# A change to a kernel

A Trainium2 kernel in Tile for eight cores. Each change is traced through the code before it is run; then its result is given, and at the end why.

## The inputs

From the reference program:

~~~python
D_MODEL = 1024
BATCH = 1
SEQ = 256
DEPTH = 2
N_MOD = 6
CONV_CH = 512
CONV_WIDTH = 31
N_HEADS = 8
HEAD_DIM = 64
ATTN_W = N_HEADS * HEAD_DIM
IDX_HEADS = 8
IDX_DIM = 32
TOPK_MAX = 256
Q_BLOCK = 128
ROPE_THETA = 10000.0
INDEX_SCALE = (IDX_DIM ** -0.5) * (IDX_HEADS ** -0.5)
N_BRANCH = 2
N_GROUPS = 4
EXPERTS_PER_GROUP = 8
N_EXPERTS = N_GROUPS * EXPERTS_PER_GROUP
TOP_K_INNER = 2
D_EXPERT = 256
EPS = 1e-6
IN_SIZES = (CONV_CH, CONV_CH, ATTN_W, HEAD_DIM, HEAD_DIM, IDX_HEADS * IDX_DIM, IDX_DIM, IDX_HEADS, N_BRANCH * D_MODEL)
N_IN = 2 * CONV_CH + ATTN_W + 2 * HEAD_DIM + IDX_HEADS * IDX_DIM + IDX_DIM + IDX_HEADS + N_BRANCH * D_MODEL
kernel_name = "hybrid_conformer_dsa_hmoe_adaln"
_drawn_inputs = setup_float32
def setup_float32(seed: int = 0) -> dict:
    key = jax.random.key(0)
    ks = jax.random.split(key, 32)
    f32 = jnp.float32
    def nrm(k, shape, scale):
        return jax.random.normal(k, shape, f32) * scale
    D = D_MODEL
    return {
        "x": nrm(ks[0], (BATCH, SEQ, D), 1.0),
        "c": nrm(ks[1], (BATCH, D), 1.0),
        "w_ada": nrm(ks[2], (DEPTH, D, N_MOD * D), 0.5 * D ** -0.5),
        "b_ada": nrm(ks[3], (DEPTH, N_MOD * D), 0.02),
        "g_norm1": 1.0 + nrm(ks[4], (DEPTH, D), 0.02),
        "w_in": nrm(ks[5], (DEPTH, D, N_IN), D ** -0.5),
        "q_norm_g": 1.0 + nrm(ks[6], (DEPTH, HEAD_DIM), 0.02),
        "k_norm_g": 1.0 + nrm(ks[7], (DEPTH, HEAD_DIM), 0.02),
        "conv_w": nrm(ks[8], (DEPTH, CONV_WIDTH, CONV_CH), CONV_WIDTH ** -0.5),
        "conv_b": nrm(ks[9], (DEPTH, CONV_CH), 0.02),
        "conv_ln_g": 1.0 + nrm(ks[10], (DEPTH, CONV_CH), 0.02),
        "conv_ln_b": nrm(ks[11], (DEPTH, CONV_CH), 0.02),
        "w_conv_out": nrm(ks[12], (DEPTH, CONV_CH, D), CONV_CH ** -0.5),
        "b_conv_out": nrm(ks[13], (DEPTH, D), 0.02),
        "w_attn_out": nrm(ks[14], (DEPTH, ATTN_W, D), ATTN_W ** -0.5),
        "w_out": nrm(ks[15], (DEPTH, D, D), D ** -0.5),
        "g_norm2": 1.0 + nrm(ks[16], (DEPTH, D), 0.02),
        "w_group": nrm(ks[17], (DEPTH, D, N_GROUPS), D ** -0.5),
        "b_group": nrm(ks[18], (DEPTH, N_GROUPS), 0.01),
        "w_router": nrm(ks[19], (DEPTH, D, N_EXPERTS), D ** -0.5),
        "b_router": nrm(ks[20], (DEPTH, N_EXPERTS), 0.01),
        "w_gate": nrm(ks[21], (DEPTH, N_EXPERTS, D, D_EXPERT), D ** -0.5),
        "w_up": nrm(ks[22], (DEPTH, N_EXPERTS, D, D_EXPERT), D ** -0.5),
        "w_down": nrm(ks[23], (DEPTH, N_EXPERTS, D_EXPERT, D), D_EXPERT ** -0.5),
    }
def setup_float32(seed=0):
    import zlib
    import numpy as np
    out = dict(_drawn_inputs(seed))
    spreads = {}
    factors = {'g_norm1': 5.105,
     'q_norm_g': 8.0,
     'k_norm_g': 8.0,
     'conv_b': 6.818,
     'conv_ln_g': 5.895,
     'conv_ln_b': 8.0,
     'b_conv_out': 8.0,
     'g_norm2': 3.167,
     'b_group': 8.0,
     'b_router': 6.659}
    for name, (base, spread) in spreads.items():
        noise = np.random.default_rng([zlib.crc32(name.encode()), seed]).standard_normal(out[name].shape)
        drawn = base * np.exp(spread * noise) if base else spread * noise
        out[name] = __import__('jax').numpy.asarray(drawn.astype(out[name].dtype))
    for name, factor in factors.items():
        out[name] = (out[name] * factor).astype(out[name].dtype)
    return out
def setup_inputs():
    return {k: jnp.asarray(v).astype(jnp.bfloat16) for k, v in setup_float32(0).items()}
~~~

## The kernel

This version passes the check below. Parts that the changes do not touch are left out, as marked.

~~~python
import numpy as np
import concourse.bass as bass
from concourse import mybir
F32 = mybir.dt.float32
BF = mybir.dt.bfloat16
F16 = mybir.dt.float16
I32 = mybir.dt.int32
AF = mybir.ActivationFunctionType
ALU = mybir.AluOpType
AX = mybir.AxisListType
G8 = [list(range(8))]
ALL = ("core_a", "core_b", "hbm")
BIG = 1e30
REPL = -3e38
EPS = 1e-6
# ... lines 16 to 30 left out
def _tables():
# ... lines 32 to 48 left out
    ident = np.eye(128, dtype=np.float32)
# ... lines 50 to 64 left out
    own = np.stack([c64, s64, c32, s32], 1).reshape(128, 4, 8, 32).transpose(2, 0, 1, 3).copy()
# ... lines 66 to 75 left out
def kernel(tc, ins, outs):
    nc = tc.nc
    V, S, PE, GP, SP = nc.vector, nc.scalar, nc.tensor, nc.gpsimd, nc.sync
# ... lines 79 to 85 left out
    with ExitStack() as es:
        cst = es.enter_context(tc.sbuf_pool(name="cst", bufs=1))
# ... lines 88 to 95 left out
            def tile(self, shape, dt, name=None, tag=None, bufs=None):
                n = int(np.prod(shape[1:])) * (4 if dt == F32 else 2)
                if tag is None or tag in self.keep or n < 128:
                    return pool_a.tile(shape, dt, name=name, tag=tag or name, bufs=bufs or 1)
                cls, nb = (("r1k", 8) if n <= 1024 else ("r2k", 5) if n <= 2048 else ("r4k", 3) if n <= 4096 else ("r8k", 2))
                return pool_a.tile(shape, dt, name=name, tag=cls, bufs=nb)
        pool_a = act
        act = Act()
        def pt(shape, dt=F32, name="pst"):
            return ps.tile(shape, dt, name=name, tag="ps")
        def warm(n):
            t = pt([128, 2, 128], name="warm")
            for _ in range(n):
                PE.matmul(t[:], lhsT=identb, rhs=identb.unsqueeze(1).broadcast_to([128, 2, 128]), start=True, stop=True)
        after = [None]
        def ld(out, in_):
            d = SP.dma_start(out=out, in_=in_)
            if after[0] is not None:
                tc.add_manual_dep(d.ins, after[0].ins.name, mybir.DependencyInfo(mybir.DependencyClass.Sync, mybir.DependencyReason.DATA), reason="load window")
            return d
        crow = cst.tile([8, 128], BF, name="crow")
        SP.dma_start(out=crow[:], in_=ins["c"][0, :].rearrange("(r p) -> r p", p=128))
        cb = cst.tile([128, cb_np.shape[1]], BF, name="cb")
        SP.dma_start(out=cb[:, 0:128], in_=cb_d[:, 0:128])
        identb = cb[:, 0:128]
        rep = cb[0:32, 128:256]
        tri = cb[:, 256:384]
        iota = cb[:, 384:448]
        w_ada = {}
        def load_ada(l, pieces=range(4)):
            if l not in w_ada:
                w_ada[l] = wp1.tile([128, 8, 768], BF, name="w_ada", tag="w_ada")
            for hh in pieces:
                ld(w_ada[l][:, 2 * hh:2 * hh + 2, :], ins["w_ada"][l, 256 * hh:256 * hh + 256, :].rearrange("(c p) n -> p c n", p=128))
        xrow = cst.tile([32, 1024], BF, name="xrow", tag="xrow")
        rows1 = cst.tile([48, 128], BF, name="rows1")
        rows2 = cst.tile([94, 128], BF, name="rows2")
        r2 = rows2[:].rearrange("r (a p) -> r a p", a=2)
        load_ada(0, [0])
        ld(xrow[:], ins["x"][0, :, :])
        ld(rows1[32:44, :], ins["b_ada"][:, :].rearrange("l (r p) -> (l r) p", p=128))
        load_ada(0, [1])
        ld(rows1[0:16, :], ins["g_norm1"][:, :].rearrange("l (r p) -> (l r) p", p=128))
        ld(rows1[16:32, :], ins["g_norm2"][:, :].rearrange("l (r p) -> (l r) p", p=128))
        load_ada(0, [2])
        ld(rows1[44:48, :].rearrange("l (a p) -> l a p", a=2)[0:2], ins["q_norm_g"][:, :].unsqueeze(1).broadcast_to([2, 2, 64]))
        ld(rows1[46:48, :].rearrange("l (a p) -> l a p", a=2), ins["k_norm_g"][:, :].unsqueeze(1).broadcast_to([2, 2, 64]))
        load_ada(0, [3])
        ld(r2[32:94], ins["conv_w"][:, :, :].rearrange("l r p -> (l r) p").unsqueeze(1).broadcast_to([62, 2, 64]))
        ld(r2[0:16], ins["conv_ln_g"][:, :].rearrange("l (r p) -> (l r) p", p=64).unsqueeze(1).broadcast_to([16, 2, 64]))
        ld(r2[16:32], ins["conv_ln_b"][:, :].rearrange("l (r p) -> (l r) p", p=64).unsqueeze(1).broadcast_to([16, 2, 64]))
        cf = cst.tile([128, cf_np.shape[1]], F32, name="cf")
        idf = cst.tile([128, 128], F32, name="idf")
        V.tensor_copy(out=idf[:], in_=identb)
        id2 = cst.tile([128, 64], BF, name="id2")
        V.tensor_tensor(out=id2[:], in0=cb[:, 0:64], in1=cb[:, 64:128], op=ALU.add)
        ident = idf[:]
        perm64, perm32 = (cf[:, 128 * i:128 * i + 128] for i in range(2))
        dup32 = [cf[0:32, 256 + 128 * i:384 + 128 * i] for i in range(2)]
        dup64 = [cf[0:64, 512 + 128 * i:640 + 128 * i] for i in range(2)]
        selj, mask2, mask4 = cf[:, 768:800], cf[:, 800:802], cf[:, 802:806]
        hj, ht = cf[32:40, 806:810], cf[32:40, 810:812]
        own = cst.tile([128, 4, 32], F32, name="own")
        onesb = cst.tile([1, 256], BF, name="onesb")
# ... lines 160 to 167 stand in the diff
        V.memset(onesh[:], 1.0)
        ones64 = cst.tile([64, 128], F32, name="ones64")
        V.memset(ones64[:], 1.0 / 64)
        epst = cst.tile([128, 1], F32, name="epst")
        V.memset(epst[:], EPS)
        eps64 = cst.tile([128, 1], F32, name="eps64")
        V.memset(eps64[:], 64 * EPS)
        mhalf = cst.tile([128, 2], F32, name="mhalf")
        V.memset(mhalf[:], -0.5)
        dume = cst.tile([1, 1], F32, name="dume")
        hhs = []
        for e in range(4):
            t = cst.tile([128, 2, 2, 64], F16, name=f"hh{e}")
            GP.memset(t[:], 0.0)
            hhs.append(t)
        W = {}
        wi = ins["w_in"]
        def kc(ap):
            return ap.rearrange("(c p) n -> p c n", p=128)
        def load_w1(l, halves=(0, 1)):
            if 0 in halves:
                W[l] = dict(qkvi=wp1.tile([128, 8, 936], BF, name="w_qkvi", tag="w_qkvi"))
            qkvi = W[l]["qkvi"]
            for hh in halves:
                ld(qkvi[:, 4 * hh:4 * hh + 4, 512:936], kc(wi[l, 512 * hh:512 * hh + 512, 1536:1960]))
        def load_q(l):
            for hh in range(2):
                ld(W[l]["qkvi"][:, 4 * hh:4 * hh + 4, 0:512], kc(wi[l, 512 * hh:512 * hh + 512, 1024:1536]))
        def load_ab(l):
            ab = wp1.tile([128, 8, 2, 64], BF, name="w_ab", tag="w_ab")
            ld(ab[:, :, 0, :], kc(wi[l, :, bass.ds(pid * 64, 64)]))
            ld(ab[:, :, 1, :], kc(wi[l, :, bass.ds(pid * 64 + 512, 64)]))
            W[l].update(ab=ab)
        def load_w2(l):
            gt = wp1.tile([128, 8, 2, 128], BF, name="w_gt", tag="w_gt")
            ld(gt[:, :, 0, :], kc(wi[l, :, bass.ds(pid * 128 + 1960, 128)]))
            ld(gt[:, :, 1, :], kc(wi[l, :, bass.ds(pid * 128 + 2984, 128)]))
            co = wp1.tile([128, 8, 128], BF, name="w_co", tag="w_co")
            for v in range(2):
                ld(co[64 * v:64 * v + 64], ins["w_conv_out"][l, :, :].rearrange("(b p) n -> p b n", p=64))
            ao = wp1.tile([128, 4, 128], BF, name="w_ao", tag="w_ao")
            ld(ao[:], kc(ins["w_attn_out"][l, :, :]))
            W[l].update(gt=gt, co=co, ao=ao)
        def load_rt(l):
            rt = wp1.tile([128, 8, 36], BF, name="w_rt", tag="w_rt")
            ld(rt[:, :, 0:4], kc(ins["w_group"][l, :, :]))
            ld(rt[:, :, 4:36], kc(ins["w_router"][l, :, :]))
            W[l].update(rt=rt)
        def load_w3(l, pieces=range(4)):
            if "wo" not in W[l]:
                W[l]["wo"] = wp1.tile([128, 8, 1024], BF, name="w_o", tag="w_o")
            wo = W[l]["wo"]
            for hh in pieces:
                ld(wo[:, 2 * hh:2 * hh + 2, :], kc(ins["w_out"][l, 256 * hh:256 * hh + 256, :]))
# ... lines 222 to 239 left out
        def xchg(out, in_, kind, pat):
            with tc.collective(replica_groups=G8, shared_outs=[out[:]], sems=1) as cc:
                (recv,) = cc.sems
                n = cc.remote_dma_broadcast_einops(out[:], in_[:], remote_sem=recv, **{kind: pat})
                return cc.wait_inc(recv, n, acquire=[out[:]])
        def rsq(dst, src, eps=epst, exp_next=False):
            y0 = act.tile(list(dst.shape), F32, name="rsy", tag="rsy")
            S.activation(y0[:], src[:], AF.Sqrt, bias=eps[:dst.shape[0]])
            if exp_next:
                S.activation(dume[:], epst[0:1], AF.Exp)
            V.reciprocal(out=dst[:], in_=y0[:])
        def split(hi, lo, src):
            V.tensor_copy(out=hi, in_=src)
            V.tensor_tensor(out=lo, in0=src, in1=hi, op=ALU.subtract)
        def transposed(rows, n, nm):
            p = pt([128, n])
            PE.matmul(p[:], lhsT=rows[:], rhs=identb[0:n, 0:n], start=True, stop=True)
            col = cst.tile([128, n], F32, name=nm)
# ... lines 258 to 263 left out
        V.scalar_tensor_tensor(out=sc[:], in0=th[:], scalar=1.0, in1=ccol, op0=ALU.add, op1=ALU.mult)
        sc2 = act.tile([128, 8], F32, name="c_s2")
        V.tensor_scalar(out=sc2[:], in0=sc[:], scalar1=0.5, scalar2=None, op0=ALU.mult)
        chl = cst.tile([128, 8, 2], F16, name="chl")
# ... lines 268 to 280 left out
        def ada_fin(l):
            pm = ada_p[l]
            mo = cst.tile([128, 6], F32, name=f"modo{l}")
            V.tensor_reduce(out=mo[:], in_=pm[:].rearrange("p m a b -> p m (a b)"), axis=AX.X, op=ALU.add)
            mo2 = cst.tile([128, 6], F32, name=f"modp{l}")
            d = V.tensor_tensor(out=mo2[:], in0=mo[:], in1=bacol[l], op=ALU.add)
            ma = cst.tile([128, 8, 6], F32, name=f"moda{l}")
# ... lines 288 to 290 left out
        def ada_use(l):
            m = moda[l]
            for i, (j, g) in enumerate(((8, g1col[l]), (32, g2col[l]))):
                A = cst.tile([128, 8], F32, name=f"A{l}{i}")
                V.scalar_tensor_tensor(out=A[:], in0=m[:, j:j + 8], scalar=1.0, in1=g, op0=ALU.add, op1=ALU.mult)
                modA[(l, i)] = A
            hg = cst.tile([128, 8], F32, name=f"hg{l}")
            V.tensor_scalar(out=hg[:], in0=m[:, 16:24], scalar1=0.5, scalar2=None, op0=ALU.mult)
            hgate[l] = hg
        cau = cst.tile([32, 256], F32, name="cau", tag="cau")
        caub = cst.tile([32, 256], BF, name="caub")
        brow = cst.tile([1, 2, 64 + 128 + 36], BF, name="brow")
        col2b = cst.tile([128, 62], BF, name="col2b")
        lnh = cst.tile([64, 32], F32, name="lnh")
        dgs = {}
        def build_dg(i, a=0, b=31):
            if a == 0:
                dgs[i] = wp1.tile([128, 31, 64], BF, name="dg", tag="dg")
            GP.tensor_tensor(out=dgs[i][:, a:b], in0=id2[:].unsqueeze(1).broadcast_to([128, b - a, 64]),
                             in1=col2b[:, 31 * i + a:31 * i + b].unsqueeze(2).broadcast_to([128, b - a, 64]), op=ALU.mult)
        def norm_stats(x):
            sq = act.tile([128, 8, 32], F32, name="sq", tag="sq")
            S.activation(sq[:], x[:], AF.Square)
            return sq
        def norm_sum(sq):
            rd = act.tile([128, 32], F32, name="rd", tag="rd")
            V.tensor_reduce(out=rd[:], in_=sq[:].rearrange("p c t -> p t c"), axis=AX.X, op=ALU.add)
# ... lines 318 to 320 left out
        def norm_scale(x, l, i):
            xA = act.tile([128, 8, 32], F32, name="xA", tag="xA")
            V.tensor_tensor(out=xA[:], in0=x[:], in1=modA[(l, i)][:].unsqueeze(2).broadcast_to([128, 8, 32]), op=ALU.mult)
            return xA
        def norm_apply(xA, rs, l, i, nm):
            t2 = act.tile([128, 8, 32], F32, name="t2", tag="t2")
            V.tensor_tensor(out=t2[:], in0=xA[:], in1=rs[:].unsqueeze(1).broadcast_to([128, 8, 32]), op=ALU.mult)
            ho = act.tile([128, 2, 8, 32], F16, name=nm, tag=nm)
            shb = moda[l][:, 24 * i:24 * i + 8].unsqueeze(2).broadcast_to([128, 8, 32])
            V.tensor_tensor(out=ho[:, 0], in0=t2[:], in1=shb, op=ALU.add)
            t3 = act.tile([128, 8, 32], F32, name="t3", tag="t3")
            V.tensor_tensor(out=t3[:], in0=t2[:], in1=shb, op=ALU.add)
            V.tensor_tensor(out=ho[:, 1], in0=t3[:], in1=ho[:, 0], op=ALU.subtract)
            return ho
        def norm_h(x, l, i, nm):
# ... lines 336 to 340 left out
            warm(14)
# ... lines 342 to 346 left out
        V.tensor_copy(out=x[:], in_=px[:])
# ... lines 348 to 351 left out
        col1 = cst.tile([128, 48], F32, name="col1")
# ... lines 353 to 362 left out
        after[0] = ada_fin(0)
        p2 = pt([128, 94])
        PE.matmul(p2[:], lhsT=rows2[:], rhs=identb[0:94, 0:94], start=True, stop=True)
        xchg(*ada_t[0], "repeat", "R p f -> S p R f")
# ... lines 367 to 372 left out
        ld(brow[:, :, 0:64], ins["conv_b"][:, :].unsqueeze(0))
        ld(brow[:, :, 64:192], ins["b_conv_out"][:, :].unsqueeze(0))
        ld(brow[:, :, 192:196], ins["b_group"][:, :].unsqueeze(0))
        ld(brow[:, :, 196:228], ins["b_router"][:, :].unsqueeze(0))
        V.tensor_scalar(out=col2b[:], in0=p2[:, 32:94], scalar1=0.5, scalar2=None, op0=ALU.mult)
        V.tensor_scalar(out=lnh[:], in0=p2[0:64, 0:32], scalar1=0.5, scalar2=None, op0=ALU.mult)
        ctq, ctk = [], []
        def build_ct(l):
            for lst, nm, j in ((ctk, "ctk", 46), (ctq, "ctq", 44)):
                ct = cst.tile([128, 2, 32], F32, name=f"{nm}{l}")
                GP.tensor_scalar(out=ct[:], in0=own[:, 0:2, :], scalar1=col1[:, j + l:j + l + 1], scalar2=None, op0=ALU.mult)
# ... lines 384 to 386 left out
        warm(17)
        S.copy(cf[:, 256:768], cfb[:, 256:768])
        S.copy(cf[:, 0:256], cfb[:, 0:256])
        S.copy(cf[:, 768:], cfb[:, 768:])
        ada_use(0)
        ho = norm_apply(norm_scale(x, 0, 0), rs0, 0, 0, "ho")
        for l in range(2):
# ... lines 394 to 398 left out
            xchg(hah, ho[:, 0], "repeat", "R p c t -> S p R c t")
            if l == 0:
                build_dg(0, 16, 31)
            KV = [(k, v) for v in range(2) for k in range(8)]
            HA = (hah, hal)
            def comb(p, shape, nm):
                t = act.tile(shape, F32, name=nm, tag=nm)
                pat = "p m v t -> p m t v" if len(shape) == 3 else "p v t -> p t v"
                V.tensor_reduce(out=t[:], in_=p[:].rearrange(pat), axis=AX.X, op=ALU.add)
# ... lines 408 to 420 left out
            V.tensor_tensor(out=ic[:], in0=ikw[0:32].unsqueeze(1).broadcast_to([32, 2, 32]), in1=own[0:32, 2:4, :], op=ALU.mult)
            kv0 = comb(pkv, [128, 32], "kv0")
            ks = act.tile([64, 32], F32, name="ks", tag="ks")
            S.activation(ks[:], kv0[0:64], AF.Square)
            kc2 = act.tile([64, 2, 32], F32, name="kc2", tag="kc2")
            V.tensor_tensor(out=kc2[:], in0=kv0[0:64].unsqueeze(1).broadcast_to([64, 2, 32]), in1=ctk[l][0:64], op=ALU.mult)
# ... lines 427 to 447 left out
            for i in range(2):
                V.tensor_tensor(out=iqc[:, i], in0=iq0[:], in1=own[:, 2 + i, :].unsqueeze(1).broadcast_to([128, 2, 32]), op=ALU.mult)
            iwm = act.tile([40, 4, 32], F32, name="iwm", tag="iwm")
            V.tensor_tensor(out=iwm[32:40], in0=ikw[32:40].unsqueeze(1).broadcast_to([8, 4, 32]), in1=hj.unsqueeze(2).broadcast_to([8, 4, 32]), op=ALU.mult)
            piqr = pt([128, 2, 32])
            for i, pm_ in enumerate((ident, perm32)):
                PE.matmul(piqr[:], lhsT=pm_, rhs=iqc[:, i], start=i == 0, stop=i == 1)
            piw = pt([128, 2])
            PE.matmul(piw[:], lhsT=iwm[32:40].rearrange("p j q -> p (j q)"), rhs=ht, start=True, stop=True)
            iqb = act.tile([128, 2, 4, 32], F32, name="iqb", tag="iqb")
            for t in range(2):
                after[0] = V.tensor_tensor(out=iqb[:, t], in0=piqr[:, t].unsqueeze(1).broadcast_to([128, 4, 32]), in1=mask4.unsqueeze(2).broadcast_to([128, 4, 32]), op=ALU.mult)
            if l == 0:
                load_q(0)
                load_w2(0)
                load_ada(1)
            else:
                load_w2(1)
                load_rt(1)
                load_w3(1, range(3))
                gcol = cst.tile([128, 1], F32, name="gcol")
                SP.dma_start(out=gcol[:], in_=moda[1][:, bass.ds(pid + 40, 1)])
            iw = act.tile([128, 2], F32, name="iw", tag="iw")
            V.tensor_copy(out=iw[:], in_=piw[:])
            selw = act.tile([128, 2, 32], F32, name="selw", tag="selw")
            for t in range(2):
                V.tensor_scalar(out=selw[:, t], in0=selj, scalar1=iw[:, t:t + 1], scalar2=None, op0=ALU.mult)
            pvo = pt([32, 64])
            PE.matmul(pvo[:], lhsT=kv0[64:128], rhs=ident[64:128, 64:128], start=True, stop=True)
            psc = psy.tile([32, 256], F32, name="psc", tag="yp1")
            PE.matmul(psc[:], lhsT=ident[0:32, 0:32], rhs=cau[:], start=True, stop=False)
            vo = act.tile([32, 64], F32, name="vo", tag="vo")
            S.copy(vo[:], pvo[:])
            vt = act.tile([128, 2, 64], F32, name="vt", tag="vt")
            with tc.collective(replica_groups=G8, shared_outs=[kia[:], hal[:], vt[:]], sems=3) as cc:
                nk = cc.remote_dma_broadcast_einops(kia[:], kvs[:], remote_sem=cc.sems[0], repeat="R p f t -> S p R f t")
                nl = cc.remote_dma_broadcast_einops(hal[:], ho[:, 1], remote_sem=cc.sems[1], repeat="R p c t -> S p R c t")
                nv = cc.remote_dma_broadcast_einops(vt[:], vo[:], remote_sem=cc.sems[2], repeat="R (p u) d -> S (R p) u d", sizes=dict(u=2))
                cc.wait_inc(cc.sems[0], nk, acquire=[kia[:]])
                cc.wait_inc(cc.sems[1], nl, acquire=[hal[:]])
                cc.wait_inc(cc.sems[2], nv, acquire=[vt[:]])
            gh = act.tile([128, 286], F16, name="gh", tag="gh")
            GP.memset(gh[:, 0:30], 0.0)
            if l == 0:
                build_ct(1)
            rel = act.tile([128, 2, 256], F32, name="rel", tag="rel")
            prl = [pt([128, 256]) for t in range(2)]
            for t in range(2):
                PE.matmul(prl[t][:], lhsT=iqb[:, t].rearrange("p j q -> p (j q)"), rhs=kia[:, :, 1, :], start=True, stop=True)
            S.activation(rel[:, 0, :], prl[0][:], AF.Relu)
            V.tensor_scalar(out=rel[:, 1, :], in0=prl[1][:], scalar1=0.0, scalar2=None, op0=ALU.max)
            for t in range(2):
                PE.matmul(psc[:], lhsT=selw[:, t], rhs=rel[:, t, :], start=False, stop=t == 1)
            ab(1)
            tb = act.tile([64, 256], F32, name="tb", tag="tb")
            S.activation(tb[:], pab[64:128, :], AF.Tanh, scale=0.5)
            glu = act.tile([64, 256], F32, name="glu", tag="glu")
# ... lines 505 to 511 stand in the diff
            def topk(it):
                m8 = act.tile([32, 8], F32, name="m8", tag="m8", bufs=2)
                src = psc if it == 0 else wk
                V.max(out=m8[:], in_=src[:])
                V.match_replace(out=wk[:], in_to_replace=m8[:], in_values=src[:], imm_value=REPL)
            pg = psy.tile([128, 2, 256], F32, name="pg", tag="yp2")
            tg = act.tile([128, 2, 256], F32, name="tg", tag="tg")
            gmm = [(g, k, v) for g in range(2) for k, v in KV]
            def gates(n):
# ... lines 521 to 529 stand in the diff
                warm(8)
            pq = psy.tile([128, 4, 2, 32], F32, name="pq", tag="yp3")
            for m in range(4):
                mm_own(pq[:, m], 128 * m, 128)
            ql = act.tile([128, 2, 4, 32], F32, name="ql", tag="ql")
            for v in range(2):
                S.copy(ql[:, v], pq[:, :, v])
            q0 = act.tile([128, 4, 32], F32, name="q0", tag="q0")
            GP.tensor_tensor(out=q0[:], in0=ql[:, 0], in1=ql[:, 1], op=ALU.add)
            qc = act.tile([128, 2, 4, 32], F32, name="qc", tag="qc")
            for i in range(2):
                GP.tensor_tensor(out=qc[:, i], in0=q0[:], in1=ctq[l][:, i].unsqueeze(1).broadcast_to([128, 4, 32]), op=ALU.mult)
            qsb = act.tile([128, 4, 2, 32], F32, name="qsb", tag="qsb")
            for e in range(2):
                S.activation(qsb[:, :, e], q0[:], AF.Square, scale=mask2[:, e:e + 1])
            maddb = act.tile([32, 256], BF, name="maddb", tag="maddb")
            V.tensor_scalar(out=maddb[:], in0=wk[:], scalar1=REPL, scalar2=-BIG, op0=ALU.not_equal, op1=ALU.mult)
# ... lines 547 to 553 stand in the diff
            conv(0, 16)
            pqr = pt([128, 4, 32])
            for i, pm_ in enumerate((ident, perm64)):
                PE.matmul(pqr[:], lhsT=pm_, rhs=qc[:, i], start=i == 0, stop=i == 1)
            pqn = pt([128, 2])
            for t in range(2):
                PE.matmul(pqn[:, t:t + 1], lhsT=qsb[:, 2 * t:2 * t + 2].rearrange("p a e q -> p (a e q)"), rhs=ones1[:], start=True, stop=True)
            qb = act.tile([128, 4, 2, 32], F32, name="qb", tag="qb")
            for e in range(2):
                S.activation(qb[:, :, e, :], pqr[:], AF.Copy, scale=mask2[:, e:e + 1])
            qn = act.tile([128, 2], F32, name="qn", tag="qn")
            S.activation(qn[:], pqn[:], AF.Identity, bias=eps64[:])
            qsc = act.tile([128, 2], F32, name="qsc", tag="qsc")
            GP.tensor_tensor(out=qsc[:], in0=qn[:], in1=mhalf[:], op=ALU.pow)
            nqsc = act.tile([128, 2], F32, name="nqsc", tag="nqsc")
            GP.tensor_scalar(out=nqsc[:], in0=qsc[:], scalar1=-1.0, scalar2=None, op0=ALU.mult)
# ... lines 570 to 582 stand in the diff
            else:
                load_w3(1, [3])
                load_e(1, 0)
            pS = [psy.tile([128, 256], F32, name=f"pS{t}", tag=f"yp{t}") for t in range(2)]
            for t in range(2):
                PE.matmul(pS[t][:], lhsT=qb[:, 2 * t:2 * t + 2].rearrange("p a e q -> p (a e q)"), rhs=kia[:, :, 0, :], start=True, stop=False)
                PE.matmul(pS[t][:], lhsT=rep, rhs=caub[:], start=False, stop=False)
# ... lines 590 to 597 stand in the diff
            for t in range(2):
                mx = act.tile([128, 1], F32, name="mx", tag="mx", bufs=2)
                V.tensor_reduce(out=mx[:], in_=pS[t][:], axis=AX.X, op=ALU.max)
                nm = act.tile([128, 1], F32, name="nmx", tag="nmx", bufs=2)
# ... lines 602 to 626 stand in the diff
                pp = pt([128, 256])
                for t in range(2):
                    PE.matmul(pp[:, 128 * t:128 * t + 128], lhsT=P[:, t, u::2], rhs=dgi[:, t, :], start=True, stop=True)
                if u == 0:
# ... lines 631 to 637 stand in the diff
            pTv = pT[:].rearrange("p u (a e q) -> p u a e q", e=2, q=32)
# ... lines 639 to 645 stand in the diff
            V.tensor_tensor(out=xn[:], in0=xg[:], in1=lnh[:, 16 + 8 * l:24 + 8 * l].unsqueeze(2).broadcast_to([64, 8, 32]), op=ALU.add)
            xt = act.tile([64, 8, 32], F32, name="xt", tag="xt")
            S.activation(xt[:], xn[:], AF.Tanh)
            cz = act.tile([64, 8, 32], F32, name="cz", tag="cz")
            V.scalar_tensor_tensor(out=cz[:], in0=xt[:], scalar=1.0, in1=xn[:], op0=ALU.add, op1=ALU.mult)
            czh = act.tile([128, 8, 32], F16, name="czh", tag="czh")
            S.copy(czh[0:64], cz[:])
            V.tensor_tensor(out=czh[64:128], in0=cz[:], in1=czh[0:64], op=ALU.subtract)
            n = cc3.remote_dma_broadcast_einops(oa[:], oh_[:], remote_sem=cc3.sems[0], repeat="R p v h q -> S p R v h q")
            n = cc3.remote_dma_broadcast_einops(cza[:], czh[:], remote_sem=cc3.sems[1], repeat="R p b t -> S p R b t")
            cc3.wait_inc(cc3.sems[0], n, acquire=[oa[:]])
            wcz = cc3.wait_inc(cc3.sems[1], n, acquire=[cza[:]])
            blk3.__exit__(None, None, None)
            after[0] = wcz
            load_g(l, l)
            S.activation(tg[:], pg[:], AF.Tanh, scale=0.5)
            dum = act.tile([1, 1], F32, name="dum", tag="dum")
            S.activation(dum[:], epst[0:1], AF.Sqrt)
            pya = pt([128, 256])
            for b in range(4):
                for v in range(2):
                    PE.matmul(pya[:], lhsT=w["ao"][:, b, :], rhs=oa[:, :, v, b, :], start=(b, v) == (0, 0), stop=(b, v) == (3, 1))
            mc = act.tile([128, 256], F32, name="mc", tag="mc")
            V.scalar_tensor_tensor(out=mc[:], in0=tg[:, 1, :], scalar=1.0, in1=pya[:], op0=ALU.add, op1=ALU.mult)
            pyc = psy.tile([128, 256], F32, name="pyc", tag="yp3")
            PE.matmul(pyc[:], lhsT=brow[:, l, 64:192], rhs=onesb[:], start=True, stop=False)
            for b in range(8):
                PE.matmul(pyc[:], lhsT=w["co"][:, b, :], rhs=cza[:, :, b, :], start=False, stop=b == 7)
            ma = act.tile([128, 256], F32, name="ma", tag="ma")
            V.scalar_tensor_tensor(out=ma[:], in0=tg[:, 0, :], scalar=1.0, in1=pyc[:], op0=ALU.add, op1=ALU.mult)
            V.tensor_tensor(out=ma[:], in0=ma[:], in1=mc[:], op=ALU.add)
            mh = act.tile([128, 8, 2, 32], F16, name="mh", tag="mh")
            mav = ma[:].rearrange("p (s t) -> p s t", t=32)
            split(mh[:, :, 0, :], mh[:, :, 1, :], mav)
            mo = act.tile([128, 8, 2, 32], F16, name="mo", tag="mo")
            warm(11)
            wmo = xchg(mo, mh, "rearrange", "R p S v t -> S p R v t")
            after[0] = wmo
            if l == 0:
                load_rt(0)
                load_u(0, 0)
                load_d(0, 0)
                load_gu(0, 1)
            else:
                load_u(1, 1)
                load_d(1, 1)
                load_gu(1, 2)
            x1 = act.tile([128, 8, 32], F32, name="x1", tag="x", bufs=2)
            for hf in range(2):
                cs = slice(4 * hf, 4 * hf + 4)
                pw = pt([128, 4, 2, 32])
                for m in range(4):
                    for k in range(8):
                        PE.matmul(pw[:, m], lhsT=w["wo"][:, k, 512 * hf + 128 * m:512 * hf + 128 * m + 128], rhs=mo[:, k], start=k == 0, stop=k == 7)
                dx = act.tile([128, 4, 32], F32, name="dx", tag="dx", bufs=2)
                V.tensor_reduce(out=dx[:], in_=pw[:].rearrange("p m v t -> p m t v"), axis=AX.X, op=ALU.add)
                V.tensor_tensor(out=dx[:], in0=dx[:], in1=hgate[l][:, cs].unsqueeze(2).broadcast_to([128, 4, 32]), op=ALU.mult)
                V.tensor_tensor(out=x1[:, cs], in0=x[:, cs], in1=dx[:], op=ALU.add)
            warm(14)
# ... lines 705 to 711 left out
            def evac_t(i, eng):
                dst = h2t[:, i // 2, 512 * (i % 2):512 * (i % 2) + 512]
                src = pht[i][:].rearrange("p c f -> p (c f)")
                if eng == "a":
                    S.copy(dst, src)
                else:
                    V.tensor_copy(out=dst, in_=src)
# ... lines 719 to 731 left out
            if l == 1:
                x1t = act.tile([32, 1024], F32, name="x1t", tag="x1t")
                x1s = cst.tile([128, 2, 128], F32, name="x1s", tag="xrow")
                px1 = [psy.tile([32, 4, 128], F32, name=f"px1{i}", tag=f"yp{2 + i}") for i in range(2)]
                for c in range(8):
                    PE.matmul(px1[c // 4][:, c % 4], lhsT=x1[:, c, :], rhs=ident, start=True, stop=True)
                pg2 = pt([128, 128])
                PE.matmul(pg2[:], lhsT=gcol[:].broadcast_to([128, 128]), rhs=ident, start=True, stop=True)
                g2s = cst.tile([128, 128], F32, name="g2s", tag="cau")
# ... lines 741 to 745 left out
            V.tensor_tensor(out=em[:], in0=pr[:, 4:36].rearrange("p (g e) -> p g e", e=8), in1=goh[:].unsqueeze(2).broadcast_to([32, 4, 8]), op=ALU.mult)
            ei = act.tile([32, 8], F32, name="ei", tag="ei")
            V.tensor_reduce(out=ei[:], in_=em[:].rearrange("p g e -> p e g"), axis=AX.X, op=ALU.add)
# ... lines 749 to 751 left out
            V.scalar_tensor_tensor(out=sel[:], in0=ei[:].unsqueeze(1).broadcast_to([32, 4, 8]), scalar=t8[:, 1:2], in1=goh[:].unsqueeze(2).broadcast_to([32, 4, 8]), op0=ALU.is_ge, op1=ALU.mult)
# ... lines 753 to 756 left out
            S.activation(ee[:], ei[:], AF.Exp, bias=nt[:, 0:1])
            ge = act.tile([32, 4], F32, name="ge", tag="ge")
            gs = act.tile([32, 1], F32, name="gs", tag="gs")
            S.activation(ge[:], pr[:, 0:4], AF.Exp, bias=nt[:, 1:2], accum_out=gs[:])
            if l == 1:
                for i in range(2):
                    S.copy(x1t[:, 512 * i:512 * i + 512], px1[i][:].rearrange("p c f -> p (c f)"))
                S.copy(g2s[:], pg2[:])
# ... lines 765 to 772 left out
            V.scalar_tensor_tensor(out=cm[:], in0=e2[:].unsqueeze(1).broadcast_to([32, 4, 8]), scalar=rden[:], in1=goh[:].unsqueeze(2).broadcast_to([32, 4, 8]), op0=ALU.mult, op1=ALU.mult)
            selp = act.tile([128, 3, 4], F16, name="selp", tag="selp")
            GP.memset(selp[:, 0], 0.0)
# ... lines 776 to 781 left out
            with tc.collective(replica_groups=G8, shared_outs=[cmt[:], selp[:]] + [t[:] for t in h2g] + ([x1s[:]] if l == 1 else ax), sems=2 + NV + 1) as cc:
                n = cc.remote_dma_broadcast_einops(h2g[0][:], h2t[:, 0], remote_sem=cc.sems[2], repeat="R (p u) f -> S (R p) u f", sizes=dict(u=2))
                n1 = cc.remote_dma_broadcast_einops(selp[:, 1:3], sel[:].rearrange("p g e -> p (g e)"), remote_sem=cc.sems[1], rearrange="R (p u) (S e) -> S (R p) u e", sizes=dict(u=2, e=4))
                for v in range(1, NV):
                    n = cc.remote_dma_broadcast_einops(h2g[v][:], h2t[:, v], remote_sem=cc.sems[2 + v], repeat="R (p u) f -> S (R p) u f", sizes=dict(u=2))
                n0 = cc.remote_dma_broadcast_einops(cmt[:], cm[:].rearrange("p g e -> p (g e)"), remote_sem=cc.sems[0], rearrange="R (p u) (S e) -> S (R p) u e", sizes=dict(u=2, e=4))
                if l == 1:
                    nx = cc.remote_dma_broadcast_einops(x1s[:], x1t[:], remote_sem=cc.sems[3], rearrange="R (p u) (S f) -> S (R p) u f", sizes=dict(u=2, f=128))
                else:
                    na = cc.remote_dma_broadcast_einops(ada_t[1][0][:], ada_t[1][1][:], remote_sem=cc.sems[4], repeat="R p f -> S p R f")
                cc.wait_inc(cc.sems[1], n1, acquire=[selp[:]])
                for v in range(NV):
                    wh2 = cc.wait_inc(cc.sems[2 + v], n, acquire=[h2g[v][:]])
                cc.wait_inc(cc.sems[0], n0, acquire=[cmt[:]])
                if l == 1:
                    cc.wait_inc(cc.sems[3], nx, acquire=[x1s[:]])
                else:
                    cc.wait_inc(cc.sems[4], na, acquire=[ada_t[1][0][:]])
# ... lines 800 to 813 left out
            warm(8 if l == 0 else 4)
            pps = pt([128, 2, 4])
            PE.matmul(pps[:], lhsT=tri, rhs=selp[:, 1:2].broadcast_to([128, 2, 4]), start=True, stop=False)
            PE.matmul(pps[:], lhsT=tri, rhs=selp[:, 2:3].broadcast_to([128, 2, 4]), start=False, stop=False)
# ... lines 818 to 822 left out
            V.scalar_tensor_tensor(out=pm[:], in0=pps[:], scalar=1.0, in1=selp[:, 1:3], op0=ALU.add, op1=ALU.mult)
            warm(4)
# ... lines 825 to 832 left out
            def onehot(pr):
                V.tensor_tensor(out=G[:, pr], in0=iota.unsqueeze(1).unsqueeze(1).broadcast_to([128, 2, 2, 64]),
                                in1=pm[:, :, 2 * pr:2 * pr + 2].unsqueeze(3).broadcast_to([128, 2, 2, 64]), op=ALU.is_equal)
            def gather(pr):
                hg = act.tile([128, NV, 8, 2, CAP], F16, name="hg", tag="hg")
                for v in range(NV):
                    for hf in range(2):
# ... lines 840 to 844 left out
                        if hf == 0:
                            S.copy(hg[:, v, 0:4], pgh[:])
# ... lines 847 to 849 left out
            def slots():
# ... lines 851 to 861 left out
                for pr in range(2):
                    S.copy(gt[:, pr].rearrange("s (q u) -> s u q", u=2) if l == 0 else gt[:, pr].rearrange("s (u q) -> s u q", u=2), pgt_[:, pr])
            def up(e, hg):
# ... lines 865 to 871 left out
                for j, (i, m, v, k) in enumerate(seq):
# ... lines 873 to 877 left out
                V.scalar_tensor_tensor(out=sg[:], in0=tgt[:], scalar=1.0, in1=pgu[:, 0], op0=ALU.add, op1=ALU.mult)
                hh = hhs[e]
                V.tensor_tensor(out=hh[:, 0, :, 0:CAP], in0=sg[:], in1=pgu[:, 1], op=ALU.mult)
                if NV == 2:
                    hd = act.tile([128, 2, CAP], F32, name="hd", tag="hd")
                    V.tensor_tensor(out=hd[:], in0=sg[:], in1=pgu[:, 1], op=ALU.mult)
                    V.tensor_tensor(out=hh[:, 1, :, 0:CAP], in0=hd[:], in1=hh[:, 0, :, 0:CAP], op=ALU.subtract)
# ... lines 885 to 893 left out
            def evac_Y(pr, Y):
                Yh = act.tile([128, NV, 1024], F16, name="Yh", tag="Yh")
                for i in range(2):
# ... lines 897 to 901 left out
                    if NV == 2:
                        V.scalar_tensor_tensor(out=Yh[:, 1, fs], in0=Y[i][:], scalar=cslot[:, pr:pr + 1], in1=Yh[:, 0, fs], op0=ALU.mult, op1=ALU.subtract)
# ... lines 904 to 913 left out
            def gated(i, c0, n, dst, src, eng):
                if eng == "v":
                    V.tensor_tensor(out=dst, in0=src, in1=g2c[:, 2 * i + c0:2 * i + c0 + n].unsqueeze(1).unsqueeze(3).broadcast_to([128, 8, n, 32]), op=ALU.mult)
                else:
                    for c in range(n):
                        S.activation(dst[:, :, c], src[:, :, c], AF.Copy, scale=g2c[:, 2 * i + c:2 * i + c + 1])
            def dt(shape, i=0):
                return pt(shape) if l == 0 else psy.tile(shape, F32, name="dt", tag=f"yp{2 + i}")
            def dense():
                buf = wp1.tile([128, NV, 10, 256], F16, name="hT", tag="w_o")
                hT, hid = buf[:, :, 0:8], buf[:, :, 8:10]
                for v in range(NV):
                    for c in range(8):
# ... lines 927 to 929 left out
                        S.copy(hT[:, v, c], ptr[:].rearrange("p u q -> p (u q)"))
                pyd = py if l == 1 else [psy.tile([128, 2, 256], F32, name="pyd", tag=f"yp{i}") for i in range(4)]
                for e in range(4):
                    pcb = dt([128, 2, 128])
                    for u in range(2):
                        for v in range(2):
                            PE.matmul(pcb[:, u], lhsT=cmh[:, u, v, e:e + 1].broadcast_to([128, 128]), rhs=identb, start=v == 0, stop=v == 1)
# ... lines 937 to 946 left out
                    V.scalar_tensor_tensor(out=tgd[:], in0=tgd[:], scalar=1.0, in1=pd[0][:], op0=ALU.add, op1=ALU.mult)
                    V.tensor_tensor(out=tgd[:], in0=tgd[:], in1=pd[1][:], op=ALU.mult)
                    V.tensor_tensor(out=tgd[:], in0=tgd[:], in1=cbs[:].unsqueeze(1).broadcast_to([128, 2, 256]), op=ALU.mult)
                    V.tensor_copy(out=hid[:, 0], in_=tgd[:])
                    if NV == 2:
                        V.tensor_tensor(out=hid[:, 1], in0=tgd[:], in1=hid[:, 0], op=ALU.subtract)
# ... lines 953 to 990 left out
                py.append(psy.tile([128, 2, 256], F32, name="py", tag=f"yp{i}") if i < 2 else pt([128, 2, 256]))
# ... lines 992 to 999 left out
            if l == 1:
# ... lines 1001 to 1006 left out
                col = tc.collective(replica_groups=G8, shared_outs=so, sems=2 + 2 * l)
# ... lines 1008 to 1018 left out
            for i in range(4):
                scatter(1, Yh, py, i, (1,) if l == 0 else None) if l == 1 or i > 1 else None
                if l == 1:
                    dst = yo[:, i // 2, 4 * (i % 2):4 * (i % 2) + 4, :]
                    src = py[i][:].rearrange("p c (a t) -> p (c a) t", a=2)
                    if i % 2 == 0:
                        V.tensor_copy(out=dst, in_=src)
                    else:
                        S.copy(dst, src)
                    continue
                dst = yo[:, i // 2, :, 2 * (i % 2):2 * (i % 2) + 2, :]
                src = py[i][:].rearrange("p c (s t) -> p s c t", t=32)
                gated(i, 0, 2, dst, src, "v" if i % 2 == 0 else "a")
# ... lines 1032 to 1039 left out
            col = tc.collective(replica_groups=G8, shared_outs=so, sems=2 + 2 * l)
# ... lines 1041 to 1048 left out
            S.activation(dume[:], epst[0:1], AF.Sqrt)
            warm(12)
            ada_use(1)
            with blk as cc:
                for i in range(2):
                    n = cc.remote_dma_broadcast_einops(yi[:, i], yo[:, i], remote_sem=cc.sems[i], rearrange="R p S c t -> S p R c t")
                for i in range(2):
                    wyi = cc.wait_inc(cc.sems[i], n, acquire=[yi[:, i]])
            after[0] = wyi
            x = act.tile([128, 8, 32], F32, name="x2", tag="x", bufs=2)
            for i in range(2):
                ys = act.tile([128, 4, 32], F32, name="ys", tag="ys")
                V.tensor_reduce(out=ys[:].rearrange("p c t -> p (c t)"), in_=yi[:, i].rearrange("p r c t -> p (c t) r"), axis=AX.X, op=ALU.add)
                V.tensor_tensor(out=x[:, 4 * i:4 * i + 4], in0=x1[:, 4 * i:4 * i + 4], in1=ys[:], op=ALU.add)
        xo = act.tile([128, 2, 128], BF, name="xo")
        with blk as cc:
            for u in range(2):
                n = cc.remote_dma_broadcast_einops(yi[:, u], yo[:, u], remote_sem=cc.sems[u], rearrange="R p S f -> S p R f")
            for u in range(2):
                cc.wait_inc(cc.sems[u], n, acquire=[yi[:, u]])
# ... lines 1069 to 1073 left out
                V.tensor_tensor(out=xo[:, u], in0=t[:], in1=x1s[:, u], op=ALU.add)
                n2 = cc.remote_dma_broadcast_einops(xa[:, u], xo[:, u], remote_sem=cc.sems[2 + u], repeat="R p f -> S p R f")
            for u in range(2):
                cc.wait_inc(cc.sems[2 + u], n2, acquire=[xa[:, u]])
        for u in range(2):
            SP.dma_start(out=outs[0][0, :, :].rearrange("(p u) f -> u p f", u=2)[u], in_=xa[:, u].rearrange("p r f -> p (r f)"))
~~~

## The check

Each version is built for the chip and then run in the instruction-level simulator with its race detector on. The run must end, and the outputs must be finite and agree with the reference within bounds. A version can fail by a data race, a semaphore race, a deadlock, NaN or inf, wrong values, a read of memory that it has not written, or a refusal by the build. The simulator fills memory that was never written with NaN and refuses most reads of bytes that still belong to an earlier tile. Tile gives a tile its slot at its first write; tiles of one tag take their slots in the order in which the code first writes them, while other ready work may be reordered; a deadlock over slots is found when the kernel is built.

## Change 1, to the kernel above

~~~diff
--- before.py
+++ after.py
@@ -160,8 +160,10 @@
         V.memset(onesb[:], 1.0)
         onesD = cst.tile([128, 128], F32, name="onesD")
         V.memset(onesD[:], 1.0 / 1024)
-        onesC = cst.tile([64, 64], F32, name="onesC")
-        V.memset(onesC[:], 1.0 / 512)
+        onesS = cst.tile([128, 2], F32, name="onesS")
+        V.memset(onesS[:], 0.0)
+        V.memset(onesS[0:64, 0:1], 1.0 / 512)
+        V.memset(onesS[64:128, 1:2], 1.0 / 512)
         ones1 = cst.tile([128, 1], F32, name="ones1")
         V.memset(ones1[:], 1.0)
         onesh = cst.tile([128, 1], F16, name="onesh")
@@ -505,7 +507,6 @@
             def do_glu():
                 V.scalar_tensor_tensor(out=glu[:], in0=tb[:], scalar=1.0, in1=pab[0:64, :], op0=ALU.add, op1=ALU.mult)
                 S.copy(gh[0:64, 30:286], glu[:])
-                GP.tensor_tensor(out=gh[64:128, 30:286], in0=glu[:], in1=gh[0:64, 30:286], op=ALU.subtract)
             if l == 0:
                 GP.tensor_copy(out=caub[:], in_=cau[:])
             wk = act.tile([32, 256], F32, name="wk", tag="wk")
@@ -521,9 +522,11 @@
                 for _ in range(n):
                     g, k, v = gmm.pop(0)
                     PE.matmul(pg[:, g, :], lhsT=w["gt"][:, k, g, :], rhs=HA[v][:, :, k, :], start=(k, v) == (0, 0), stop=(k, v) == (7, 1))
-            for it in range(3):
+            for it in range(2):
                 topk(it)
             do_glu()
+            topk(2)
+            V.tensor_tensor(out=gh[64:128, 30:286], in0=glu[:], in1=gh[0:64, 30:286], op=ALU.subtract)
             for it in range(3, 8):
                 topk(it)
             if l == 0:
@@ -547,7 +550,7 @@
             pc = pt([64, 256])
             PE.matmul(pc[:], lhsT=brow[:, l, 0:64], rhs=onesb[:], start=True, stop=False)
             if l == 1:
-                warm(14)
+                warm(6)
             def conv(a, b):
                 for i in range(a, b):
                     PE.matmul(pc[:], lhsT=dgs[l][:, i, :], rhs=gh[:, i:i + 256], start=False, stop=i == 30)
@@ -570,13 +573,14 @@
             conv(16, 31)
             cy = act.tile([64, 256], F32, name="cy", tag="cy")
             S.copy(cy[:], pc[:])
-            ca = act.tile([64, 8, 32], F32, name="ca", tag="ca")
+            cas = act.tile([128, 8, 32], F32, name="cas", tag="cas")
+            ca = cas[0:64]
             cza = pool_a.tile([128, 8, 8, 32], F16, name="cza", tag="r8k", bufs=2)
             oa = act.tile([128, 8, 2, 4, 32], F16, name="oa", tag="oa")
-            blk3 = tc.collective(replica_groups=G8, shared_outs=[ca[:], oa[:], cza[:]], sems=3)
+            blk3 = tc.collective(replica_groups=G8, shared_outs=[ca, oa[:], cza[:]], sems=3)
             cc3 = blk3.__enter__()
-            n = cc3.remote_dma_broadcast_einops(ca[:], cy[:], remote_sem=cc3.sems[2], rearrange="R p (S t) -> S p R t")
-            wca = cc3.wait_inc(cc3.sems[2], n, acquire=[ca[:]])
+            n = cc3.remote_dma_broadcast_einops(ca, cy[:], remote_sem=cc3.sems[2], rearrange="R p (S t) -> S p R t")
+            wca = cc3.wait_inc(cc3.sems[2], n, acquire=[ca])
             after[0] = wca
             if l == 0:
                 load_w3(0)
@@ -590,8 +594,7 @@
             for t in range(2):
                 PE.matmul(pS[t][:], lhsT=rep, rhs=maddb[:], start=False, stop=True)
             gates(2)
-            sx = act.tile([64, 8, 32], F32, name="sx", tag="sx")
-            S.activation(sx[:], ca[:], AF.Square)
+            S.activation(cas[64:128], ca, AF.Square)
             P = act.tile([128, 2, 256], F32, name="P", tag="P")
             sm = act.tile([128, 2], F32, name="sm", tag="sm")
             dgi = act.tile([128, 2, 128], F32, name="dgi", tag="dgi")
@@ -602,25 +605,24 @@
                 V.tensor_tensor(out=nm[:], in0=mx[:], in1=nqsc[:, t:t + 1], op=ALU.mult)
                 S.activation(P[:, t, :], pS[t][:], AF.Exp, bias=nm[:], scale=qsc[:, t:t + 1], accum_out=sm[:, t:t + 1])
             pst = pt([32, 2])
-            for i, src in enumerate((ca, sx)):
-                for r in range(8):
-                    PE.matmul(pst[:, i:i + 1], lhsT=src[:, r, :], rhs=onesC[:, 0:1], start=r == 0, stop=r == 7)
+            for r in range(8):
+                PE.matmul(pst[:], lhsT=cas[:, r, :], rhs=onesS[:], start=r == 0, stop=r == 7)
             mus = act.tile([32, 2], F32, name="mus", tag="mus")
             mu2 = act.tile([32, 1], F32, name="mu2", tag="mu2")
-            S.activation(mu2[:], pst[:, 0:1], AF.Square)
-            S.activation(mus[:, 1:2], pst[:, 1:2], AF.Identity, bias=epst[0:32])
-            S.copy(mus[:, 0:1], pst[:, 0:1])
-            GP.tensor_tensor(out=mus[:, 1:2], in0=mus[:, 1:2], in1=mu2[:], op=ALU.subtract)
-            GP.tensor_tensor(out=mus[:, 1:2], in0=mus[:, 1:2], in1=mhalf[0:32, 0:1], op=ALU.pow)
+            V.tensor_copy(out=mus[:], in_=pst[:])
+            GP.tensor_tensor(out=mu2[:], in0=mus[:, 0:1], in1=mus[:, 0:1], op=ALU.mult)
+            GP.tensor_tensor(out=mu2[:], in0=mus[:, 1:2], in1=mu2[:], op=ALU.subtract)
+            GP.tensor_scalar(out=mus[:, 1:2], in0=mu2[:], scalar1=EPS, scalar2=-0.5, op0=ALU.add, op1=ALU.pow)
             pbc = [pt([64, 32]) for _ in range(2)]
-            gates(10)
-            PE.matmul(pbc[0][:], lhsT=mus[:, 0:1].broadcast_to([32, 64]), rhs=ident[0:32, 0:32], start=True, stop=True)
+            gates(4)
+            for i in range(2):
+                PE.matmul(pbc[i][:], lhsT=mus[:, i:i + 1].broadcast_to([32, 64]), rhs=ident[0:32, 0:32], start=True, stop=True)
             for t in range(2):
                 ri = act.tile([128, 1], F32, name="ri", tag="ri", bufs=2)
                 V.reciprocal(out=ri[:], in_=sm[:, t:t + 1])
                 V.tensor_scalar(out=dgi[:, t, :], in0=ident, scalar1=ri[:], scalar2=None, op0=ALU.mult)
             xc = act.tile([64, 8, 32], F32, name="xc", tag="xc")
-            V.tensor_tensor(out=xc[:], in0=ca[:], in1=pbc[0][:].unsqueeze(1).broadcast_to([64, 8, 32]), op=ALU.subtract)
+            V.tensor_tensor(out=xc[:], in0=ca, in1=pbc[0][:].unsqueeze(1).broadcast_to([64, 8, 32]), op=ALU.subtract)
             V.tensor_tensor(out=xc[:], in0=xc[:], in1=lnh[:, 8 * l:8 * l + 8].unsqueeze(2).broadcast_to([64, 8, 32]), op=ALU.mult)
             pT = act.tile([128, 2, 256], F32, name="pT", tag="pT")
             for u in range(2):
@@ -631,7 +633,6 @@
                     V.tensor_copy(out=pT[:, u, :], in_=pp[:])
                 else:
                     S.copy(pT[:, u, :], pp[:])
-            PE.matmul(pbc[1][:], lhsT=mus[:, 1:2].broadcast_to([32, 64]), rhs=ident[0:32, 0:32], start=True, stop=True)
             xg = act.tile([64, 8, 32], F32, name="xg", tag="xg")
             V.tensor_tensor(out=xg[:], in0=xc[:], in1=pbc[1][:].unsqueeze(1).broadcast_to([64, 8, 32]), op=ALU.mult)
             po = pt([128, 4, 32])
@@ -639,7 +640,7 @@
             for e in range(2):
                 for u in range(2):
                     PE.matmul(po[64 * e:64 * e + 64], lhsT=vt[:, u, :], rhs=pTv[:, u, :, e, :], start=u == 0, stop=u == 1)
-            gates(20)
+            gates(len(gmm))
             oh_ = act.tile([128, 2, 4, 32], F16, name="oh_", tag="oh_")
             split(oh_[:, 0], oh_[:, 1], po[:])
             xn = act.tile([64, 8, 32], F32, name="xn", tag="xn")
~~~

### Trace

1. The diff, hunk by hunk.
 - `onesC` [64,64] becomes `onesS` [128,2] F32 in `cst`, with three V memsets.
 - `do_glu` loses its GP subtract into `gh[64:128, 30:286]`.
 - The top-k trips become 0,1, then `do_glu`, then 2, then the subtract on V, then 3..7.
 - `warm(14)` becomes `warm(6)` for l == 1.
 - `ca` becomes `cas[0:64]` of a [128,8,32] F32 tile, and the collective names `ca`.
 - `sx` goes; ACT writes squares into `cas[64:128]`.
 - `pst` becomes one group of 8 matmuls; the statistics move to V and GP; both `pbc` matmuls come early; `gates(10)` becomes `gates(4)`.
 - The late `pbc[1]` matmul goes.
 - `gates(20)` becomes `gates(len(gmm))`.

2. `onesS`: is every byte written, and do overlapping memsets stay in order? `V.memset(onesS[:], 0.0)` covers 128x2. `onesS[0:64, 0:1]` and `onesS[64:128, 1:2]` then set 1/512. These are write-after-write on one tile, which Tile tracks. Starts at partitions 0 and 64 sit on quadrant boundaries. The row shrinks from 256 to 8 bytes, so `cst` does not grow. Every printed use of `onesC` is among the removed lines.

3. The subtract on V: `in0=glu[:]`, `in1=gh[0:64, 30:286]`, output `gh[64:128, 30:286]`. Both SBUF inputs start at partition 0, so the Trainium skill's hang for two VectorE inputs in different quadrants does not arise. The output moves 64 partitions up, as `czh[64:128]` does from `cz[:]`.
 Who writes the inputs? `glu` is written by the V instruction in `do_glu()`, and `gh[0:64, 30:286]` by `S.copy`; both are traced before the subtract, so Tile makes V wait for ACT. The subtract precedes `conv(0, 16)`, which reads all of `gh[:, i:i+256]`. Columns 0..29 still come from `GP.memset(gh[:, 0:30], 0.0)`. For i = 0, 15 and 30 the reads are columns 0..255, 15..270 and 30..285, all written.

4. Top-k count: `range(2)` gives trips 0 and 1, then `topk(2)`, then 3..7: eight trips, in order. Trip 0 reads `psc`, later ones `wk`. `do_glu` touches neither `wk` nor `m8`, so `maddb` sees the same `wk`. `m8` rotates through two slots as before.

5. `cas` size and class: 8*32*4 = 1024 bytes per partition. `Act.tile` counts only `shape[1:]`, so this is the figure `ca` had, class "r1k" unless kept. The keep set is in left-out lines. `sx`, also 1024 bytes, disappears, so one request fewer is made. `cas` is last read by `xc`, the place where `ca` was last read. Could slots of that class deadlock? No printed tile lives longer through this edit apart from order among temporaries, and the demand falls.

6. Is all of `cas` written before `pst` reads it with K = 128? Zeros in `onesS` would not hide a NaN. The broadcast `rearrange="R p (S t) -> S p R t"` brings, for R = 0..7, 64 partitions x 32 values: `cas[0:64]` is full after `wait_inc(..., acquire=[ca])`. `S.activation(cas[64:128], ca, AF.Square)` reads all 64x8x32 and fills the other half. The matmul with r = 0, then 4, then 7 reads `cas[:, r, :]`, which depends on both writers.

7. Can a peer's write race with the local half? The peers' destination is partitions 0..63 only; the ACT output is 64..127. ACT also reads `ca`, so it runs after the acquire. `shared_outs=[ca, oa[:], cza[:]]` names the bytes that are received. As to the former holder of the slot, the tile as one object waits for its release. The shape of `ca` is the [64,8,32] that `ca[:]` had, and `ca[:, r, :]`-style use is gone, leaving whole-AP uses that need no `[:]`.

8. ACT legality: input at partition 0, output at 64, equal count of 64. `S.activation(tb[:], pab[64:128, :], ...)` is the reverse shift, 64 to 0, within the same program.

9. `pst` values: out[t, 0] = sum over p < 64 and r of ca/512, since column 0 of `onesS` is zero above 63; out[t, 1] = sum of squares/512. These equal the former two groups over 64*8 = 512 channels. One group with `start=r == 0` writes both columns, so the bank's bits are cleared once and trips 1..7 accumulate. The former code had two consecutive groups there; the new form is simpler.

10. Statistics: V copies `pst` to `mus`, a legal fp32 PSUM read. GP then works only on SBUF, as GPSIMD cannot touch PSUM: mu2 = m*m; mu2 = E2 - mu2, elementwise in place on one column; `mus[:, 1:2]` = (mu2 + 1e-6)^-0.5. The former order was E2 + EPS - m^2, the same up to fp32 rounding. Is pow with immediates on GP accepted? `GP.tensor_tensor(..., op=ALU.pow)` for `qsc` and `GP.tensor_scalar` for `nqsc` are each present; their combination is new, and the Trainium skill does not say otherwise or confirm it. The GP-to-GP dependence through `mu2` falls to Tile's semaphores.

11. PSUM order for tag "ps": was pst, pbc0, pp, pp, pbc1, po; now pst, pbc0, pbc1, pp, pp, po. The slot count is left out, but `prl` holds two tiles at once. Take two slots: pbc0 may use the second; pbc1 waits for `pst`, freed by the V copy, which also feeds `mus`. pp0 waits for pbc0, freed by `xc`, whose V input needs only `ca` and pbc0. pp1 waits for whichever of pp0 and pbc1 is freed first: pp0 by V's copy, pbc1 by `xg`, which needs `xc` and pbc1 but neither pp. V's copy of pp0 precedes `xg` in code and needs pp0 alone. po then waits for whichever of pbc1 and pp1 is freed first. No cycle even so.

12. PE against the other engines: PE reaches `pbc[1]` after GP's pow, which needs V's `mus` copy, which needs `pst`, earlier on PE. `pp` needs `dgi` from V, which needs `sm` from ACT's Exp, which needs `pS`, earlier on PE. The graph is acyclic. `xg` reads `pbc[1]`, whose writer now stands earlier; the removed line took no wait with it that another reader needs.

13. Gates: `KV` has 16 pairs, two g, so `gmm` has 32. Was 2 + 10 + 20 = 32. Now 2 + 4 = 6, and `len(gmm)` is evaluated before the call as 26. Total 32. Group g = 0 ends at the 16th matmul, before g = 1 starts with its clear of the shared bank; finished sums keep their data. `tg` reads after all 32.

14. `warm(6)` writes only its own scratch tile; nothing reads it.

15. Weighing: no certain fault follows from the printed lines. The riskiest new access is the K = 128 read of `cas`, which is covered by `wait_inc(..., acquire=[ca])` and the ACT square into `cas[64:128]`. The residue is the builder's acceptance of the GP pow with immediates and of a half tile as shared output. The forecast is a pass.

Verdict before the run: it passes the check (chance of passing: 84 in 100).

### Result

The version was refused by the build.

~~~text
AssertionError: tensor_scalar on nc.gpsimd: op0=add and op1=pow must each be one of bypass, add, subtract, mult, max, min, is_equal, is_gt, is_ge, is_le, is_lt, the Pool engine's TENSOR_SCALAR op set (neuron-cc: NCC_IXCG966 "Instruction engine check failed (Pool)"; a bit-vector op pair is a Vector-engine-only form there, NCC_IBIR766). not_equal and the bit-vector ops run on nc.vector.tensor_scalar; divide, pow, mod and abs_max on neither engine's tensor_scalar
~~~

## Trying a fix

The message refuses a `tensor_scalar` on `nc.gpsimd` with `op0=add` and `op1=pow`: the Pool set for that instruction holds add but not pow, and VectorE's `tensor_scalar` has no pow either. The pair stands in `GP.tensor_scalar(out=mus[:, 1:2], in0=mu2[:], scalar1=EPS, scalar2=-0.5, op0=ALU.add, op1=ALU.pow)`, which change 1 introduced. Step 10 asked about it and left it open. Before, EPS came in through the bias of an ACT Identity, and pow ran as `GP.tensor_tensor` with `mhalf[0:32, 0:1]`. A repair must add EPS to E2 - m*m and raise the sum to -0.5 in accepted forms. Splitting the line on GP supplies both and keeps the statistics off ACT. `qsc` already uses the tensor form of pow; no other printed `tensor_scalar` has pow.

~~~diff
--- before.py
+++ after.py
@@ -613,5 +613,6 @@
             GP.tensor_tensor(out=mu2[:], in0=mus[:, 0:1], in1=mus[:, 0:1], op=ALU.mult)
             GP.tensor_tensor(out=mu2[:], in0=mus[:, 1:2], in1=mu2[:], op=ALU.subtract)
-            GP.tensor_scalar(out=mus[:, 1:2], in0=mu2[:], scalar1=EPS, scalar2=-0.5, op0=ALU.add, op1=ALU.pow)
+            GP.tensor_scalar(out=mu2[:], in0=mu2[:], scalar1=EPS, scalar2=None, op0=ALU.add)
+            GP.tensor_tensor(out=mus[:, 1:2], in0=mu2[:], in1=mhalf[0:32, 0:1], op=ALU.pow)
             pbc = [pt([64, 32]) for _ in range(2)]
             gates(4)
~~~

The add is in the listed set, and the tensor form of pow with `mhalf` passed the build before the change. Both operands are [32, 1] F32 at partition 0, and the extra write of `mu2` is ordered by Tile, with no new tile or slot. What remains is the half tile `ca` as a shared output, the PSUM slot order with both `pbc` matmuls early, and the values. None shows a fault in the trace. Chance of passing: 86 in 100.

The patched version passed the check.

The pass confirms that the Pool engine takes the add as `tensor_scalar` and the power as `tensor_tensor`, and that the half tile `ca`, the PSUM order and the values hold in the check; the patched version was not run on a chip. The fault is cured at the price of one more GP instruction, and nothing of the change is given up. "Keeps the statistics off ACT" holds from `pst` on: the squares in `cas[64:128]` are still ACT's.

## Why change 1 failed

The rule comes from the assertion: each operation of a `tensor_scalar` on the Pool engine must be in that instruction's own set, whatever another instruction form on the same engine accepts. Before the change the printed lines kept to this. The power was a `tensor_tensor` with its exponent read from a constant tile, and every printed `GP.tensor_scalar` did a multiplication.

On a chip. The build refuses this version, so no program exists and nothing reaches a chip.

The trace in hindsight. Step 10 met the very line, noted that "their combination is new", and let it go. It joined two separate facts, `pow` on `GP.tensor_tensor` and `mult` on `GP.tensor_scalar`, as if an operation legal in one instruction were legal in the other.

The printed code hinted at the difference. The constant tile `mhalf` was kept to feed -0.5 to `tensor_tensor`, although a `tensor_scalar` immediate would need no tile, and both printed uses of `pow` before the change took that longer way. That is a hint and no proof, since the op set was not printed before the run.

Step 15 named the `cas` read as riskiest and left the GP operation as residue. The `cas` read and the other residue, half a tile as shared output, stand unchanged in the patched version and were accepted.

To carry over. When a change moves an ALU operation to another instruction form on GPSIMD, check `op0` and `op1` against that form's own op set: `pow` passes there in `tensor_tensor` with a tensor exponent and is refused in `tensor_scalar`, on GPSIMD and on VectorE alike.
